# A change to a kernel

A Trainium2 kernel in Tile. Each change is traced through the code before it is run; then its result is given, and at the end why.

## The inputs

From the reference program:

~~~python
D_MODEL = 1024
BATCH = 1
SEQ = 512
DEPTH = 2
D_FF = 2816
RMS_EPS = 1e-6
HY_WIDTH = D_MODEL // 2
HY_ORDER = 2
HY_SHORT_CONV = 3
HY_EMB = 33
HY_BANDS = (HY_EMB - 1) // 2
HY_FILTER_HIDDEN = 64
HY_DECAY_TARGET = 1e-2
HY_FAST_DECAY = 0.3
HY_SLOW_DECAY = 1.5
HY_MOD_SHIFT = 0.05
HY_NORM_EPS = 1e-6
ATTN_GROUPS = ((128, 1), (512, 4), (2048, 16))
N_GROUPS = len(ATTN_GROUPS)
HEADS_PER_GROUP = 8
HEAD_DIM = 64
N_ATTN_HEADS = N_GROUPS * HEADS_PER_GROUP
ATTN_WIDTH = HEADS_PER_GROUP * HEAD_DIM
BAND = max(w // (2 * d) for (w, d) in ATTN_GROUPS)
N_BUCKETS = 32
BUCKET_MAX_EXACT = 8
BUCKET_MAX_DIST = 1024
NEG_INF = -1e30
RG_WIDTH = D_MODEL // 2
RG_BLOCKS = 8
RG_BLOCK = RG_WIDTH // RG_BLOCKS
RG_CONV = 4
RG_CONV_LEFT = 2
RG_C = 8.0
N_BRANCH = 3
HY_COLS = (HY_ORDER + 1) * HY_WIDTH
ATTN_QKV_COLS = 3 * N_ATTN_HEADS * HEAD_DIM
RG_COLS = 2 * RG_WIDTH
IN_COLS = HY_COLS + ATTN_QKV_COLS + RG_COLS
kernel_name = "hybrid_hyena_dilated_attn_rglru_macaron"
~~~

The reference program's inputs, by name, type and shape:

~~~text
x: float32 [1, 512, 1024]
ffn1_norm: float32 [2, 1024]
ffn1_wg: float32 [2, 1024, 2816]
ffn1_wu: float32 [2, 1024, 2816]
ffn1_wd: float32 [2, 2816, 1024]
mix_norm: float32 [2, 1024]
w_in: float32 [2, 1024, 7168]
hy_conv_w: float32 [2, 3, 1536]
hy_conv_b: float32 [2, 1536]
hy_w1: float32 [2, 33, 64]
hy_b1: float32 [2, 64]
hy_w2: float32 [2, 64, 64]
hy_b2: float32 [2, 64]
hy_w3: float32 [2, 64, 64]
hy_b3: float32 [2, 64]
hy_freq: float32 [2, 64]
hy_wout: float32 [2, 64, 2048]
hy_skip: float32 [2, 2, 512]
rel_bias: float32 [32, 24]
rg_conv_w: float32 [2, 4, 512]
rg_conv_b: float32 [2, 512]
rg_wa: float32 [2, 2, 8, 64, 64]
rg_ba: float32 [2, 2, 512]
rg_wx: float32 [2, 2, 8, 64, 64]
rg_bx: float32 [2, 2, 512]
rg_lambda: float32 [2, 2, 512]
w_gate: float32 [2, 1024, 3072]
b_gate: float32 [2, 3072]
w_proj_hy: float32 [2, 512, 1024]
w_proj_attn: float32 [2, 512, 1024]
w_proj_rg: float32 [2, 512, 1024]
w_out: float32 [2, 1024, 1024]
ffn2_norm: float32 [2, 1024]
ffn2_wg: float32 [2, 1024, 2816]
ffn2_wu: float32 [2, 1024, 2816]
ffn2_wd: float32 [2, 2816, 1024]
final_norm: float32 [1024]
~~~

## The kernel

This version passes the check below. Parts that the changes do not touch are left out, as marked.

~~~python
import math
from collections import deque
from contextlib import ExitStack
import concourse.bass as bass
import concourse.tile as tile
from concourse import mybir
from concourse._compat import with_exitstack
F32 = mybir.dt.float32
F32R = mybir.dt.float32r
AF = mybir.ActivationFunctionType
ALU = mybir.AluOpType
AX = mybir.AxisListType
DM, SEQ, DEPTH, DFF = 1024, 512, 2, 2816
HYW, RGW, ATW = 512, 512, 512
HY_COLS, QKV_COLS = 1536, 4608
N_BUCKETS, MAX_EXACT, MAX_DIST = 32, 8, 1024
NEG = -1e30
EPS = 1e-6
BW = (384, 256, 256)
NS = 34
HP = 20
F0, F1 = 0, 6
RF, RM = 1.35, 1.6
TWO_PI = 2.0 * math.pi
def shape_constants():
    import numpy as np
    f4 = np.float32
    def split(t):
        t = np.asarray(t, np.float64)
        def r12(v):
            m, e = np.frexp(v)
            return np.ldexp(np.rint(m * 4096.0) / 4096.0, e)
        hi = r12(t)
        return hi.astype(f4), r12(t - hi).astype(f4)
    c = {}
    c["ident"] = np.eye(128, dtype=f4)
    L = SEQ
# ... lines 38 to 51 left out
    hi, lo = split(fwd)
    c["fwd_hi"], c["fwd_lo"] = np.ascontiguousarray(hi), np.ascontiguousarray(lo)
    c["inv"] = np.ascontiguousarray((np.stack(cos + sin, axis=1) / 512.0).astype(f4))
    def bucket(rel):
        half = N_BUCKETS // 2
        n = abs(rel)
        nf = f4(max(n, 1))
        large = MAX_EXACT + int(f4(f4(np.log(f4(nf / f4(MAX_EXACT)))) / f4(math.log(MAX_DIST / MAX_EXACT)))
                                * f4(half - MAX_EXACT))
        return (half if rel > 0 else 0) + (n if n < MAX_EXACT else min(large, half - 1))
    for g in range(3):
        oh = np.zeros((N_BUCKETS, BW[g]), f4)
        mk = np.full((8, BW[g]), NEG, f4)
# ... lines 65 to 77 left out
VROWS = [
# ... lines 79 to 83 left out
def trunk(ctx: ExitStack, tc: tile.TileContext, A, out, depth=DEPTH):
    nc = tc.nc
    V, S, P, T = nc.vector, nc.scalar, nc.gpsimd, nc.tensor
    def pool(name, bufs, space=None):
        kw = {"space": space} if space is not None else {}
        return ctx.enter_context(tc.tile_pool(name=name, bufs=bufs, **kw))
    cp = pool("const", 1)
    sp = pool("slots", NS)
    tp = pool("tmp", 6)
    rp = pool("raw", 2)
    wp = pool("wts", 6)
    mp = pool("misc", 1)
    pm = pool("pmm", 3, bass.MemoryType.PSUM)
    px = pool("pst", 3, bass.MemoryType.PSUM)
    po = pool("pout", 2, bass.MemoryType.PSUM)
    dp = pool("dram", 1, bass.MemoryType.DRAM)
    def slot(name, dt=F32):
        return sp.tile([128, 2, 512], dt, tag="sl", name=name)
    def tmp(name, dt=F32):
        return tp.tile([128, 512], dt, tag="t", name=name)
    def mmps(name):
        return pm.tile([128, 512], F32, tag="mm", name=name)
    def stps(name):
        return px.tile([128, 512], F32, tag="st", name=name)
    def ops(name):
        return po.tile([128, 512], F32, tag="o", name=name)
    def flat(t):
        return t.rearrange("p a b -> p (a b)")
    def split(hi, lo, src):
        S.copy(hi, src)
        V.tensor_tensor(lo, src, hi.bitcast(F32), ALU.subtract)
    def timed(t):
        return t.rearrange("p (s r) -> p r s", r=4)
    def residues(t):
        return t.rearrange("p (r s) -> p r s", r=4)
    def mm3(ps, lh, ll, rh, rl, first, last):
        T.matmul(ps, lh, rh, start=first, stop=False)
        T.matmul(ps, lh, rl, start=False, stop=False)
        T.matmul(ps, ll, rh, start=False, stop=last)
    ident = cp.tile([128, 128], F32, name="ident")
    ones = cp.tile([128, 128], F32, name="ones")
    prog = []
    lanes, turn = [deque(), deque()], [0]
    alive = set()
    def main(fn, src=None, kc=4, cols=256):
        prog.append((fn, src, kc, cols, 0))
    def pump(n, lane=None):
        for _ in range(n):
# ... lines 132 to 134 left out
            while live:
# ... lines 136 to 140 left out
                except StopIteration:
                    alive.discard(q[0][0])
                    q.popleft()
                    live = [x for x in live if x]
            else:
                return
    def push(name, gen, lane=0):
        alive.add(name)
        lanes[lane].append((name, gen))
    def drain(name):
        while name in alive:
            pump(1, next(q for q in lanes if any(n == name for n, _ in q)))
    rate, credit = [1], [0]
    def run_prog():
# ... lines 155 to 157 left out
        def load(j):
            _, src, kc, cols, _ = prog[wsteps[j]]
            raw = rp.tile([128, 4, 256], F32, tag="raw", name="raw")
            nc.sync.dma_start(raw[:, :kc, :cols], src.rearrange("(k p) n -> p k n", p=128))
            raws[j] = raw
        def prep(j):
# ... lines 164 to 166 left out
            for k0 in range(0, kc, 2):
                kk = min(2, kc - k0)
                hi = wp.tile([128, 2, 256], F32R, tag="hi", name="whi")
                lo = wp.tile([128, 2, 256], F32R, tag="lo", name="wlo")
# ... lines 171 to 175 left out
        def ahead(n):
            while nxt_raw[0] < min(n, len(wsteps)):
                load(nxt_raw[0])
                nxt_raw[0] += 1
        def prepare(n):
            while nxt_prep[0] < min(n, len(wsteps)):
                prep(nxt_prep[0])
                nxt_prep[0] += 1
# ... lines 184 to 198 left out
        for i, (fn, src, kc, cols, _) in enumerate(prog):
# ... lines 200 to 210 left out
        pump(10 ** 6)
    def pair(W, X, evac, name):
        nk = W.shape[0] // 128
        st = {}
        for k0 in range(0, nk, 4):
            kc = min(4, nk - k0)
            def fn(w, k0=k0, kc=kc):
                if k0 == 0:
                    st["ps"] = [mmps(f"{name}{c}") for c in range(2)]
                xs = X()
                for c in range(2):
                    for k in range(kc):
                        hi, lo = w[k]
                        xh, xl = xs[k0 + k]
                        mm3(st["ps"][c], hi[:, c * 128:(c + 1) * 128], lo[:, c * 128:(c + 1) * 128],
                            xh, xl, k0 + k == 0, k0 + k == nk - 1)
                    if k0 + kc == nk:
                        with tc.high_priority(HP):
                            evac(c, st["ps"][c])
            main(fn, W[k0 * 128:(k0 + kc) * 128, :], kc)
    class Norm:
        def __init__(self, name, gcol):
            self.name, self.gcol = name, gcol
            self.xh, self.xl, self.x = [], [], []
            self.acc = mp.tile([128, 512], F32, tag="acc", name="acc")
# ... lines 236 to 250 left out
        def end(self):
            ps = stps("ssq")
            for b in range(4):
                T.matmul(ps[:, b:b + 1], self.acc[:, b * 128:b * 128 + 128], ones[:, 0:1], start=True, stop=True)
            s = mp.tile([128, 24], F32, tag="fv", name="fv")
            self.R = spread(rsqrt_cols(s, ps[:, 0:4]))
    def rsqrt_cols(s, total):
        a, q, r, t = (s[:, 8 + 4 * i:12 + 4 * i] for i in range(4))
        V.tensor_scalar(a, total, 1.0 / DM, EPS, ALU.mult, ALU.add)
        S.activation(q, a, AF.Sqrt)
        V.reciprocal(r, q)
        V.tensor_tensor(t, a, r, ALU.mult)
        V.tensor_tensor(t, t, r, ALU.mult)
        V.tensor_scalar(t, t, -0.5, 1.5, ALU.mult, ALU.add)
        V.tensor_tensor(r, r, t, ALU.mult)
        return r
    def spread(r):
        ps = stps("rb")
        dg = tmp("dg")
        for b in range(4):
            V.tensor_scalar(dg[:, b * 128:b * 128 + 128], ident, r[:, b:b + 1], None, ALU.mult)
            T.matmul(ps[:, b * 128:b * 128 + 128], ones, dg[:, b * 128:b * 128 + 128], start=True, stop=True)
        R = mp.tile([128, 512], F32, tag="R", name="R")
        S.copy(R, ps)
        return R
    vec, vcol = [], []
    def rows_to_cols(dst, src, n):
        raw = tmp("vraw")
        nc.sync.dma_start(raw[0:n, 0:128], src.rearrange("(a p) -> a p", p=128))
        ps = stps("vps")
        T.transpose(ps[:, 0:n], raw[0:n, 0:128], ident[0:n, 0:n])
        V.tensor_copy(dst, ps[:, 0:n])
    def load_vectors(ls, lead):
        for l in ls:
            cols = {}
            vt = cp.tile([128, 148], F32, name=f"vec{l}")
# ... lines 287 to 310 left out
    def vc(l, nm, i=0, n=1):
        o = vcol[l][nm] + i
        return vec[l][:, o:o + n]
    hs = []
    def h(k):
        return hs[k // 2][:, k % 2]
    nc.sync.dma_start(ident, A["ident"])
    P.memset(ones, 1.0)
    g0 = cp.tile([128, 8], F32, name="g0")
    xt = [slot(f"x{b}") for b in range(4)]
    def load_x(a):
        for b in range(4):
            nc.sync.dma_start(xt[b][:, a], A["x"][b::4, a * 512:a * 512 + 512])
        if a == 0:
            rows_to_cols(g0, A["ffn1_norm"][0], 8)
    state = {}
    class First:
        def __init__(self):
            self.gcol, self.x, self.cp = g0, [], []
            self.s = mp.tile([128, 24], F32, tag="fv", name="fv")
# ... lines 331 to 343 left out
        def copies(self):
            for k, ps in self.cp:
                (S.copy if k % 2 else V.tensor_copy)(h(k), ps)
            self.cp = []
        def squares(self, a):
            for b in range(4):
                junk = tmp("junk")
                S.activation(junk, xt[b][:, a], AF.Square, accum_out=self.s[:, a * 4 + b:a * 4 + b + 1])
        def end(self):
            s = self.s
            V.tensor_tensor(s[:, 0:4], s[:, 0:4], s[:, 4:8], ALU.add)
            self.R = spread(rsqrt_cols(s, s[:, 0:4]))
    state["norm"] = First()
    hyst = [dict() for _ in range(depth)]
    def ffn(l, which, next_norm):
        wg, wu, wd = A[f"ffn{which}_wg"][l], A[f"ffn{which}_wu"][l], A[f"ffn{which}_wd"][l]
        hid = []
        X = lambda: state["norm"].x
        for fp in range(DFF // 256):
            st = {}
            def ev_g(c, ps, st=st):
                t = tmp("silu")
                V.tensor_tensor(t, ps, state["norm"].R, ALU.mult)
                S.activation(t, t, AF.Silu)
                st[c] = t
            def ev_u(c, ps, st=st):
                if c == 0:
                    st["hi"], st["lo"] = slot("hidh", F32R), slot("hidl", F32R)
                t = tmp("up")
                V.tensor_tensor(t, ps, state["norm"].R, ALU.mult)
                V.tensor_tensor(t, t, st[c], ALU.mult)
                split(st["hi"][:, c], st["lo"][:, c], t)
                hid.append((st["hi"][:, c], st["lo"][:, c]))
            pair(wg[:, fp * 256:(fp + 1) * 256], X, ev_g, "g")
            pair(wu[:, fp * 256:(fp + 1) * 256], X, ev_u, "u")
            if which == 1 and fp == F0:
                main(lambda: (push("filter", hy_filter(l, hyst[l])), rate.__setitem__(0, RF)))
            if which == 1 and fp == F1:
                main(lambda: (drain("filter"), rate.__setitem__(0, 1)))
                if l == 0:
                    main(lambda: (push("bias", bias_rows()), push("vecs", load_vectors(range(1, depth), 4))))
        def begin():
            state["next"] = next_norm()
        if next_norm is None:
            down_tokens(wd, hid)
            return
        main(begin)
        for d in range(4):
            def ev_d(c, ps, d=d):
                k = 2 * d + c
                V.scalar_tensor_tensor(h(k), ps, 0.5, h(k), ALU.mult, ALU.add)
                state["next"].add(k, h(k))
            pair(wd[:, d * 256:(d + 1) * 256], lambda: hid, ev_d, "d")
        def end():
            hid.clear()
            state["next"].end()
            state["norm"] = state["next"]
        main(end)
    Dbias = [dp.tile([8, 128 * BW[g]], F32, name=f"dbias{g}") for g in range(3)]
    BO = (0, BW[0], BW[0] + BW[1])
    def bias_rows():
        rel = mp.tile([N_BUCKETS, 24], F32, tag="rel", name="rel")
        nc.gpsimd.dma_start(rel, A["rel_bias"])
        oh, mk = flat(slot("oh")), flat(slot("mk"))
        for g in range(3):
            cs = slice(BO[g], BO[g] + BW[g])
            nc.gpsimd.dma_start(oh[0:N_BUCKETS, cs], A[f"onehot{g}"])
            nc.gpsimd.dma_start(mk[0:8, cs], A[f"mask{g}"])
        for _ in range(4):
            yield
        for g in range(3):
            w, cs = BW[g], slice(BO[g], BO[g] + BW[g])
            ps = stps("bps")
            T.matmul(ps[0:8, 0:w], rel[:, g * 8:g * 8 + 8], oh[0:N_BUCKETS, cs], start=True, stop=True)
            V.tensor_tensor(mk[0:8, cs], mk[0:8, cs], ps[0:8, 0:w], ALU.add)
            wide = Dbias[g].rearrange("h (r w) -> h r w", w=w)
            for r0 in range(0, 128, 32):
                nc.gpsimd.dma_start(wide[:, r0:r0 + 32], mk[0:8, cs].unsqueeze(1).to_broadcast([8, 32, w]))
                yield
    Kd = dp.tile([2, 2, 2, 128, 1024], F32, name="kspec")
    MAGIC = 12582912.0
    C1 = 6.28125
    C2 = 0.0019350051879882812
    C3 = TWO_PI - C1 - C2
    def quarter(t):
        return t.rearrange("p a (x b) -> p (a x) b", b=256)
    def fwd_tables(neg):
        hi, lo = slot("fth", F32R), slot("ftl", F32R)
        r = {}
        for nm, t in (("hi", hi), ("lo", lo)):
            nc.gpsimd.dma_start(t.rearrange("p a (x b) -> p (a x) b", b=128), A[f"fwd_{nm}"][:, 0:8])
            tv = t.rearrange("p a (x b) -> p (a x) b", b=128)
            for q in range(8):
                r[nm, q] = tv[:, q]
        if neg:
            ng = slot("ftn", F32R)[:, 0].rearrange("p (x b) -> p x b", b=128)
            nc.gpsimd.dma_start(ng[:, 0:2], A["fwd_hi"][:, 8:10])
            nc.gpsimd.dma_start(ng[:, 2:4], A["fwd_lo"][:, 8:10])
            r["hi", 8], r["hi", 9], r["lo", 8], r["lo", 9] = ng[:, 0], ng[:, 1], ng[:, 2], ng[:, 3]
        return r
    def hy_filter(l, st):
        v4 = tmp("v4")
        for i, nm in enumerate(("hy_freq", "hy_b1", "hy_b2", "hy_b3")):
            nc.gpsimd.dma_start(v4[i:i + 1, 0:64], A[nm][l].unsqueeze(0))
        w = slot("hyw")[0:64, 0]
        nc.gpsimd.dma_start(w[0:33, 0:64], A["hy_w1"][l])
        nc.gpsimd.dma_start(w[:, 64:128], A["hy_w2"][l])
        nc.gpsimd.dma_start(w[:, 128:192], A["hy_w3"][l])
        zf = tmp("zf")
        nc.gpsimd.dma_start(zf[0:33, :], A["zfeat"])
        ps = stps("v4t")
        T.transpose(ps[0:64, 0:4], v4[0:4, 0:64], ident[0:4, 0:4])
        fb = mp.tile([64, 8], F32, tag="fb", name="fb")
# ... lines 457 to 460 left out
        for i in range(3):
            ps = stps("mlp")
            T.matmul(ps[0:64, :], w[0:kk, i * 64:(i + 1) * 64], src[0:kk, :], start=True, stop=True)
            pre = tmp("pre")[0:64, :]
            S.activation(pre, ps[0:64, :], AF.Identity, bias=fb[:, 4 + i:5 + i], scale=fb[:, 0:1])
            yield
            n = tmp("nn")[0:64, :]
            V.tensor_scalar(n, pre, 1.0 / TWO_PI, MAGIC, ALU.mult, ALU.add)
            V.tensor_scalar(n, n, MAGIC, None, ALU.subtract)
            for cc in (C1, C2, C3):
                V.scalar_tensor_tensor(pre, n, -cc, pre, ALU.mult, ALU.add)
            V.tensor_scalar(pre, pre, 3.1415925, -3.1415925, ALU.min, ALU.max)
            yield
            hd = tmp("hd")
            S.activation(hd[0:64, :], pre, AF.Sin)
            src, kk = hd, 64
            yield
        H = mp.tile([128, 512], F32R, tag="hdn", name="hdn")
        S.copy(H[0:64, :], src[0:64, :])
        V.tensor_tensor(H[64:128, :], src[0:64, :], H[0:64, :].bitcast(F32), ALU.subtract)
        ft = fwd_tables(True)
        nrm = cp.tile([128, 8], F32, name=f"nrm{l}")
        for o in range(2):
            for hf in range(2):
                wr, we, ws = tmp("wor"), tmp("woe"), slot("wo", F32R)
                wh, wl = ws[:, 0], ws[:, 1]
                wsrc = A["hy_wout"][l].rearrange("k (d o x) -> k d o x", d=2, o=2)[:, :, o, hf * 256:hf * 256 + 256]
                for q in range(2):
                    nc.gpsimd.dma_start(wr[q * 64:q * 64 + 64, :].rearrange("p (d x) -> p d x", d=2), wsrc)
                V.tensor_tensor(we[:, 0:256], wr[:, 0:256], wr[:, 256:512], ALU.add)
                V.tensor_tensor(we[:, 256:512], wr[:, 0:256], wr[:, 256:512], ALU.subtract)
                S.copy(wh, we)
                V.tensor_tensor(wl[0:64, :], we[0:64, :], wh[0:64, :].bitcast(F32), ALU.subtract)
                dec = slot("dec")
                dv = quarter(dec)
                nc.gpsimd.dma_start(dv, A["decay"][:, :, hf * 256:hf * 256 + 256])
                tt, ka = slot("kt"), slot("kabs")
                acc, t0, p02 = ka[:, 0], tt[:, 0], tt[:, 1]
                xp, xm = ops("xp"), ops("xm")
                yield
                def expand(r):
                    ps = stps("hps")
                    at = slice(128 * r, 128 * r + 128)
                    T.matmul(ps, H[:, at], wh, start=True, stop=False)
                    T.matmul(ps, H[0:64, at], wl[0:64, :], start=False, stop=True)
                    eo = tmp("eo")
                    V.tensor_tensor(eo.rearrange("p (d x) -> p d x", d=2), ps.rearrange("p (d x) -> p d x", d=2),
                                    dv[:, r].unsqueeze(1).to_broadcast([128, 2, 256]), ALU.mult)
                    if r == 0:
                        V.tensor_tensor(eo[0:1, 0:256], eo[0:1, 0:256], eo[0:1, 256:512], ALU.add)
                        V.tensor_scalar(eo[0:1, 0:256], eo[0:1, 0:256], 0.5, None, ALU.mult)
                        V.tensor_copy(eo[0:1, 256:512], eo[0:1, 0:256])
                    es = slot("eh", F32R)
                    split(es[:, 0], es[:, 1], eo)
                    ab = tmp("kab")
                    S.activation(ab, eo, AF.Abs)
                    if r == 0:
                        V.tensor_tensor(acc[:, 0:256], ab[:, 0:256], ab[:, 256:512], ALU.max)
                    else:
                        V.tensor_tensor(ab[:, 0:256], ab[:, 0:256], ab[:, 256:512], ALU.max)
                        V.tensor_tensor(acc[:, 0:256], acc[:, 0:256], ab[:, 0:256], ALU.add)
                    return es[:, 0], es[:, 1]
                def spectrum(r, eh, el):
                    def prod(ps, q, e, first, last):
                        x0 = 256 * e
                        mm3(ps, ft["hi", q], ft["lo", q], eh[:, x0:x0 + 256], el[:, x0:x0 + 256], first, last)
                    if r in (0, 2):
                        xps = stps("xe")
                        prod(xps[:, 0:256], r, 0, True, True)
                        prod(xps[:, 256:512], 4 + r, 1, True, True)
                        if r == 0:
                            S.copy(t0, xps)
                        else:
                            V.tensor_tensor(p02, t0, xps, ALU.add)
                            V.tensor_tensor(t0, t0, xps, ALU.subtract)
                    else:
                        a, z = r == 1, r == 3
                        prod(xp[:, 0:256], r, 0, a, False)
                        prod(xp[:, 256:512], 4 + r, 1, False, z)
                        prod(xm[:, 0:256], 5 if a else 9, 0, a, False)
                        prod(xm[:, 256:512], 1 if a else 8, 1, False, z)
# ... lines 542 to 566 left out
        st["invn"] = mp.tile([128, 8], F32, tag="invn", name="invn")
        V.reciprocal(st["invn"], nrm)
        st["skip"] = mp.tile([128, 8], F32, tag="skipn", name="skipn")
        V.tensor_tensor(st["skip"], vc(l, "hy_skip", 0, 8), nrm, ALU.mult)
        yield
    def hyena(l, st):
# ... lines 573 to 580 left out
        for o in range(2):
            for hf in range(2):
                K = [slot("kms"), slot("kps")]
# ... lines 584 to 611 left out
                ZM, ZP = slot("zm"), slot("zp")
                zmv, zpv = quarter(ZM), quarter(ZP)
                V.tensor_tensor(ZM[:, 0], p02, p13, ALU.add)
                V.tensor_tensor(ZP[:, 0], p02, p13, ALU.subtract)
                V.tensor_tensor(zmv[:, 2], m02[:, 0:256], m13[:, 256:512], ALU.subtract)
                V.tensor_tensor(zpv[:, 2], m02[:, 0:256], m13[:, 256:512], ALU.add)
                V.tensor_tensor(zmv[:, 3], m02[:, 256:512], m13[:, 0:256], ALU.add)
                V.tensor_tensor(zpv[:, 3], m02[:, 256:512], m13[:, 0:256], ALU.subtract)
                yield
                Y = []
                for i, Z in enumerate((ZM, ZP)):
# ... lines 623 to 627 left out
                    p1v, zv, yv = quarter(p1), quarter(Z), quarter(y)
                    V.tensor_tensor(yv[:, 0:2], p1v[:, 0:4:2], p1v[:, 1:4:2], ALU.subtract)
                    V.tensor_tensor(yv[:, 2:4], zv[:, 0:4:2], zv[:, 1:4:2], ALU.add)
                    Y.append(y)
                    yield
                UA, VA = slot("ua"), slot("va")
                V.tensor_tensor(flat(UA), flat(Y[0]), flat(Y[1]), ALU.add)
                V.tensor_tensor(flat(VA), flat(Y[0]), flat(Y[1]), ALU.subtract)
                WA, WB = slot("wa"), slot("wb")
                uv, vv, wav, wbv = quarter(UA), quarter(VA), quarter(WA), quarter(WB)
                V.tensor_tensor(wav[:, 0:2], uv[:, 0:4:2], uv[:, 1:4:2], ALU.add)
                V.tensor_tensor(wav[:, 2:4], uv[:, 0:4:2], uv[:, 1:4:2], ALU.subtract)
                V.tensor_tensor(wbv[:, 0:2], vv[:, 0:4:2], vv[:, 3:0:-2], ALU.add)
                V.tensor_tensor(wbv[:, 2:4], vv[:, 0:4:2], vv[:, 3:0:-2], ALU.subtract)
                yield
                W = [(wav[:, 0], wav[:, 1]), (wbv[:, 0], wbv[:, 3]), (wav[:, 2], wav[:, 3]), (wbv[:, 2], wbv[:, 1])]
                while f"g{o}" not in st:
                    yield
                yield
                for jj in range(2):
                    j = 2 * hf + jj
                    ps = ops("yc")
                    for r in range(4):
                        T.matmul(ps[:, r * 128:r * 128 + 128], W[r][0][:, jj * 128:jj * 128 + 128], iv[:, r],
                                 start=True, stop=False)
                        T.matmul(ps[:, r * 128:r * 128 + 128], W[r][1][:, jj * 128:jj * 128 + 128], iv[:, 4 + r],
                                 start=False, stop=True)
                    t = tmp("yt")
                    V.scalar_tensor_tensor(t, z[j], st["skip"][:, o * 4 + j:o * 4 + j + 1], ps, ALU.mult, ALU.add)
                    V.scalar_tensor_tensor(z[j], t, st["invn"][:, o * 4 + j:o * 4 + j + 1], st[f"g{o}"][j],
                                           ALU.mult, ALU.mult)
                    if o == 1:
                        if jj == 0:
                            yh, yl = slot("yah", F32R), slot("yal", F32R)
                        split(yh[:, jj], yl[:, jj], z[j])
                        st.setdefault("y", []).append((yh[:, jj], yl[:, jj]))
                    yield
    def rg(l, st):
        GC = math.sqrt(2.0 / math.pi)
        lam = vc(l, "rg_lambda", 0, 8)
        sm = mp.tile([128, 49], F32, tag="rgs", name="rgs")
        qs = sm[:, 48:49]
        al, e, s_, s2, ac, n4, p4 = (sm[:, 8 * i:8 * i + 8] for i in (0, 1, 2, 3, 4, 0, 1))
        S.activation(al, lam, AF.Abs)
        S.activation(e, al, AF.Exp, scale=-1.0)
        V.tensor_scalar(ac, e, 2.0, None, ALU.add)
        V.reciprocal(ac, ac)
# ... lines 675 to 687 left out
        for j in range(4):
            if j % 2 == 0:
                xs, hs_, ls_ = slot("xc"), slot("xch", F32R), slot("xcl", F32R)
            c = xs[:, j % 2]
            wcol = lambda k: vc(l, "rg_conv_w", 4 * k + j)
            S.activation(c, x[j], AF.Identity, bias=vc(l, "rg_conv_b", j), scale=wcol(2))
            V.scalar_tensor_tensor(c[:, 2:], x[j][:, :-2], wcol(0), c[:, 2:], ALU.mult, ALU.add)
            V.scalar_tensor_tensor(c[:, 1:], x[j][:, :-1], wcol(1), c[:, 1:], ALU.mult, ALU.add)
            V.scalar_tensor_tensor(c[:, :-1], x[j][:, 1:], wcol(3), c[:, :-1], ALU.mult, ALU.add)
            split(hs_[:, j % 2], ls_[:, j % 2], c)
            xc.append(c)
            xh.append(hs_[:, j % 2])
            xl.append(ls_[:, j % 2])
            yield
        for j in range(4):
            sq = tmp("gsq")
            S.activation(sq, g[j], AF.Square)
            V.tensor_scalar(sq, sq, 0.044715 * GC, GC, ALU.mult, ALU.add)
            V.tensor_tensor(sq, sq, g[j], ALU.mult)
            S.activation(sq, sq, AF.Tanh)
            V.scalar_tensor_tensor(g[j], sq, 1.0, g[j], ALU.add, ALU.mult)
            yield
        hf = []
        ys = []
        def done(j, gx):
            if j % 2 == 0:
                ys.append((slot("ych", F32R), slot("ycl", F32R)))
            yh, yl = (t[:, j % 2] for t in ys[-1])
            split(residues(yh), residues(yl), timed(gx[j]))
            st.setdefault("y", []).append((yh, yl))
        for d in range(2):
            raw, wh, wl = slot("rgw"), slot("rgwh", F32R), slot("rgwl", F32R)
            P.memset(raw, 0.0)
            for q, nm in enumerate(("rg_wa", "rg_wx")):
                src = A[nm][l, d].rearrange("(j h) i o -> h i j o", h=2)
                for hh in range(2):
                    nc.gpsimd.dma_start(raw[hh * 64:hh * 64 + 64, q].rearrange("p (j o) -> p j o", o=128)
                                      [:, :, hh * 64:hh * 64 + 64], src[hh])
            split(wh, wl, raw)
            yield
            aa, qq, gx, qqs, gxs = [], [], [], [], []
            for j in range(4):
                if j % 2 == 0:
                    sa, sq_, sg = slot("aa"), slot("qq"), slot("gx")
                    qqs.append(sq_)
                    gxs.append(sg)
                a, q_, gx_ = sa[:, j % 2], sq_[:, j % 2], sg[:, j % 2]
                psr, psi = stps("psr"), stps("psi")
                w0 = slice(j * 128, j * 128 + 128)
                mm3(psr, wh[:, 0, w0], wl[:, 0, w0], xh[j], xl[j], True, True)
                mm3(psi, wh[:, 1, w0], wl[:, 1, w0], xh[j], xl[j], True, True)
                i = d * 4 + j
                tr, ti = tmp("tr"), tmp("ti")
                S.activation(tr, psr, AF.Tanh, bias=vc(l, "rg_ba", i), scale=0.5)
                S.activation(ti, psi, AF.Tanh, bias=vc(l, "rg_bx", i), scale=0.5)
                S.activation(a, tr, AF.Exp, bias=n4[:, i:i + 1], scale=n4[:, i:i + 1])
                S.activation(tr, tr, AF.Tanh, bias=p4[:, i:i + 1], scale=p4[:, i:i + 1])
                S.activation(q_, a, AF.Square)
                V.scalar_tensor_tensor(q_, q_, 1.0, tr, ALU.add, ALU.mult)
                V.scalar_tensor_tensor(gx_, ti, 1.0, xc[j], ALU.add, ALU.mult)
                aa.append(a)
                qq.append(q_)
                gx.append(gx_)
                yield
            V.tensor_scalar(qs, tr[:, 0:1], 0.0, 0.25, ALU.mult, ALU.add)
            for j in range(4):
                if j % 2 == 0:
                    q2, g2 = qqs[j // 2], gxs[j // 2]
                    S.activation(q2, q2, AF.Sqrt, scale=qs)
                    V.tensor_tensor(g2, g2, q2, ALU.mult)
                if d == 0:
                    V.tensor_tensor_scan(qq[j], aa[j], gx[j], 0.0, ALU.mult, ALU.add)
                    hf.append(qq[j])
                else:
                    V.tensor_tensor_scan(qq[j][:, ::-1], aa[j][:, ::-1], gx[j][:, ::-1], 0.0, ALU.mult, ALU.add)
                    V.tensor_tensor(gx[j], hf[j], qq[j], ALU.add)
                    V.scalar_tensor_tensor(gx[j], gx[j], 0.5, g[j], ALU.mult, ALU.mult)
                    if j > 0:
                        done(j - 1, gx)
                    if j == 3:
                        yield
                        done(3, gx)
                yield
    Vt = [cp.tile([128, 4, 2, 192], F32, name=f"vt{g}") for g in range(3)]
    def attn(l, qd, st):
        q, k = st["q"], st["k"]
        mst = mp.tile([128, 48], F32, tag="mst", bufs=2, name="mst")
        P0s, P12s = [], []
        for hh in range(4):
            c, rows = hh // 2, slice(64 * (hh % 2), 64 * (hh % 2) + 64)
            hd = qd * 4 + hh
            bt = flat(slot("bias"))
            def toep(dst, g, start, n, m):
                w = BW[g] - 1
                nc.gpsimd.dma_start(dst, Dbias[g][hd, start:start + n * w].rearrange("(p w) -> p w", w=w)[:, 0:m])
            toep(bt[:, 0:256], 0, 127, 128, 256)
            toep(bt[0:64, 256:384], 0, 191, 64, 128)
            toep(bt[64:128, 256:384], 0, 127, 64, 128)
            toep(bt[:, 384:512], 1, 127, 128, 128)
            toep(bt[:, 512:640], 2, 127, 128, 128)
            p0s, p12s = slot("p0"), slot("p12")
            p0 = flat(p0s)
            def score(ps, g, qt, kt):
                if g == 0:
                    T.matmul(ps, q[0][c][:, hh % 2, qt], k[0][c][:, hh % 2, kt], start=True, stop=False)
                    T.matmul(ps, q[0][c][rows, hh % 2, qt], st["kl"][rows, c, kt], start=False, stop=True)
                    return
                T.matmul(ps, q[g][c][rows, qt], k[g][c][rows, kt], start=True, stop=True)
            def addmax(dst, ps, b, g, blk):
                i = (g * 4 + blk) * 4 + hh
                V.tensor_tensor_reduce(dst, ps, b, 1.0, -3e38, ALU.add, ALU.max, mst[:, i:i + 1])
            ps = stps("s0")
            for j in (1, 2):
                score(ps[:, 256 * j - 256:256 * j], 0, slice(128 * j - 64, 128 * j + 64), slice(128 * j - 128, 128 * j + 128))
            for j in (1, 2):
                addmax(p0[:, 256 * j - 256:256 * j], ps[:, 256 * j - 256:256 * j], bt[:, 0:256], 0, j)
            ps = stps("s1")
            score(ps[:, 0:256], 0, slice(320, 448), slice(256, 512))
            score(ps[:, 256:384], 0, slice(384, 512), slice(384, 512))
            score(ps[0:64, 256:384], 0, slice(0, 64), slice(0, 128))
            addmax(p0[:, 512:768], ps[:, 0:256], bt[:, 0:256], 0, 3)
            addmax(p0[:, 768:896], ps[:, 256:384], bt[:, 256:384], 0, 0)
            yield
            for g in (1, 2):
                ps = stps("s2")
                for r in range(4):
                    score(ps[:, 128 * r:128 * r + 128], g, slice(128 * r, 128 * r + 128), slice(128 * r, 128 * r + 128))
                for r in range(4):
                    addmax(p12s[:, g - 1, 128 * r:128 * r + 128], ps[:, 128 * r:128 * r + 128],
# ... lines 817 to 837 left out
        ps = stps("mb")
# ... lines 839 to 847 left out
        ngm = mp.tile([128, 32], F32, tag="ngm", bufs=2, name="ngm")
        S.activation(ngm, ps[:, 0:32], AF.Copy, scale=-1.0)
        yield
        for hh in range(4):
            c = hh // 2
            p0, p12 = P0s[hh], P12s[hh]
            def ex(t, g, blk):
                i = (min(g, 1) * 4 + blk) * 4 + hh
                S.activation(t, t, AF.Exp, bias=ngm[:, i:i + 1])
# ... lines 857 to 865 left out
            for g in (1, 2):
                ps = stps("tp")
                for r in range(4):
                    T.transpose(ps[:, 128 * r:128 * r + 128], p12[:, g - 1, 128 * r:128 * r + 128], ident)
                (S.copy if g == 1 else V.tensor_copy)(t12[:, g - 1], ps)
            yield
            ps = stps("tp0")
            T.transpose(ps[:, 0:64], p0[0:64, 768:896], ident[0:64, 0:64])
            for i in range(3):
                T.transpose(ps[:, 64 + 128 * i:192 + 128 * i], p0[:, 128 * i:128 * i + 128], ident)
            S.copy(t0[:, 0:448], ps[:, 0:448])
            ps = stps("tp1")
            for i in range(3):
# ... lines 879 to 882 left out
            o = ops("pv")
            lo = 64 * (hh % 2)
            for g in (1, 2):
                for r in range(4):
                    T.matmul(o[:, r::4], Vt[g][:, r, c, lo:lo + 128], t12[:, g - 1, 128 * r:128 * r + 128],
                             start=(g == 1 and r == 0), stop=False)
            for b, (a0, a1, w0) in enumerate(((0, 192, 0), (192, 448, 64), (448, 704, 192), (704, 896, 320))):
                T.matmul(o[:, w0:w0 + a1 - a0], Vt[0][:, b, c, lo:lo + 128], t0[:, a0:a1], start=False, stop=(b == 3))
            if hh % 2 == 0:
                dy = slot("dy")
                den, yt = dy[:, 0], dy[:, 1]
                if c == 0:
                    yh, yl = slot("ybh", F32R), slot("ybl", F32R)
                S.copy(den[0:64, :], o[64:128, :])
                V.tensor_copy(yt[0:64, :], o[0:64, :])
            else:
                S.copy(den[64:128, :], o[0:64, :])
                V.tensor_copy(yt[64:128, :], o[64:128, :])
                V.reciprocal(den, den)
                V.tensor_tensor(yt, yt, den, ALU.mult)
                split(residues(yh[:, c]), residues(yl[:, c]), timed(yt))
                st.setdefault("y", []).append((yh[:, c], yl[:, c]))
            yield
    hd_ = dp.tile([4, 128, 1024], F32, name="hspill")
    def mixer(l, next_norm):
        W = A["w_in"][l]
        X = lambda: state["norm"].x
        R = lambda: state["norm"].R
        srg, shy = {}, hyst[l]
        sat = [dict(), dict()]
        def begin():
            for i in range(4):
                nc.sync.dma_start(hd_[i], flat(hs[i]))
            push("xn", normed())
        main(begin)
        xn = []
        XN = lambda: xn
        def normed():
            nm = state["norm"]
            for k in range(8):
                if k % 2 == 0:
                    a, b = slot("nh", F32R), slot("nl", F32R)
                t = tmp("xn")
                V.scalar_tensor_tensor(t, h(k), nm.gcol[:, k:k + 1], nm.R, ALU.mult, ALU.mult)
                split(a[:, k % 2], b[:, k % 2], t)
                xn.append((a[:, k % 2], b[:, k % 2]))
                if k % 2:
                    yield
            del hs[:]
        def keep(st, key, n, scale=None):
            def ev(c, ps):
                lst = st.setdefault("_" + key, [])
                if c == 0:
                    st["_s"] = slot(key)
                t = st["_s"][:, c]
                if scale is None:
                    V.tensor_tensor(timed(t), residues(ps), residues(R()), ALU.mult)
                else:
                    S.activation(t, ps, AF.Copy, scale=scale)
                lst.append(t)
                if len(lst) == n:
                    st[key] = lst
            return ev
        c0 = HY_COLS + QKV_COLS
        for key, o in (("rx", 0), ("rgate", 512)):
            ev = keep(srg, key, 4)
            for i in range(2):
                pair(W[:, c0 + o + i * 256:c0 + o + i * 256 + 256], X, ev, key)
        main(lambda: drain("xn"))
        main(lambda: push("rg", rg(l, srg)))
        main(lambda: rate.__setitem__(0, RM))
        def local(st, key, c, ps):
            if c == 0:
                st[key][0] = []
                if key == "k":
                    st["kl"] = slot("kl", F32R)
            t = slot(key + "s", F32R)
            for hd in range(2):
                a, b = slice(64 * hd, 64 * hd + 64), slice(64 - 64 * hd, 128 - 64 * hd)
                x, ta, tb = residues(ps[a, :]), timed(t[a, hd]), timed(t[b, hd])
                if key == "q":
                    S.activation(ta, x, AF.Copy, scale=0.125)
                    V.scalar_tensor_tensor(tb, x, 0.125, ta.bitcast(F32), ALU.mult, ALU.subtract)
                else:
                    S.copy(ta, x)
                    S.copy(tb, x)
                    V.tensor_tensor(timed(st["kl"][a, c]), x, ta.bitcast(F32), ALU.subtract)
            st[key][0].append(t)
        vt = []
        def values(c, ps):
            if c == 0:
                vt.append(slot("vt"))
            S.copy(timed(vt[0][:, c]), residues(ps))
            if c == 1:
                push("values", turn(vt.pop()), 1)
        def turn(t):
            yield
            for c in range(2):
                pt = stps("vT")
                for b in range(4):
                    T.transpose(pt[:, b * 128:b * 128 + 128], t[:, c, b * 128:b * 128 + 128], ident)
                V.tensor_copy(Vt[0][:, :, c].rearrange("p b (x d) -> p b x d", d=64)[:, :, 0:3:2],
                              pt.rearrange("p (b x d) -> p b x d", b=4, d=64))
            yield
        def quad(qd):
            st = sat[qd]
            st["q"], st["k"] = [None] * 3, [None] * 3
            for g in range(3):
                for key, o, sc in (("q", 0, 0.125), ("k", 1536, 1.0)):
                    d = {}
                    ev0 = keep(d, key, 2, sc)
                    def ev(c, ps, ev0=ev0, d=d, key=key, g=g):
                        if g == 0:
                            local(st, key, c, ps)
                            return
                        ev0(c, ps)
                        if c == 1:
                            st[key][g] = d[key]
                    base = HY_COLS + o + g * 512 + qd * 256
                    pair(W[:, base:base + 256], XN, ev, key)
                base = HY_COLS + 3072 + g * 512 + qd * 256
                if g == 0:
                    pair(W[:, base:base + 256], XN, values, "v")
                    continue
                pv = {}
                for kb in range(2):
                    def fn(w, kb=kb, g=g, pv=pv):
                        if kb == 0:
                            pv["ps"] = [mmps("v0"), mmps("v1")]
                        for bank in range(2):
                            ps = pv["ps"][bank]
                            for b2 in range(2):
                                b = bank * 2 + b2
                                tok = slice(128 * b, 128 * b + 128)
                                for kk in range(4):
                                    xh, xl = xn[kb * 4 + kk]
                                    wh, wl = w[kk]
                                    reg = ps[:, b2 * 256:b2 * 256 + 256]
                                    T.matmul(reg, xh[:, tok], wh, start=(kb == 0 and b2 == 0 and kk == 0), stop=False)
                                    T.matmul(reg, xh[:, tok], wl, start=False, stop=False)
                                    T.matmul(reg, xl[:, tok], wh, start=False, stop=(kb == 1 and b2 == 1 and kk == 3))
                            if kb == 1:
                                for b2 in range(2):
                                    b = bank * 2 + b2
                                    S.copy(
                                        Vt[g][:, b].rearrange("p a (x d) -> p a x d", d=64)[:, :, 0:3:2],
                                        ps[:, b2 * 256:b2 * 256 + 256].rearrange("p (a x d) -> p a x d", a=2, d=64))
                    main(fn, W[kb * 512:kb * 512 + 512, base:base + 256], 4)
            main(lambda: push(f"attn{qd}", attn(l, qd, st), 1))
        merged = []
        def gateproj(br, wname, ylist, dname, last):
            for dpi in range(4):
                st = {}
                def ev_gate(c, ps, st=st, dpi=dpi):
                    t = tmp("gz")
                    S.activation(t, ps, AF.Tanh, bias=vc(l, "b_gate", br * 8 + dpi * 2 + c), scale=0.5)
                    st[c] = t
# ... lines 1040 to 1059 left out
                pair(A[wname][l][:, dpi * 256:dpi * 256 + 256], ylist, ev_proj, "pj")
        def conv_in(key, tile0):
            d = shy
            for i in range(2):
                def ev(c, ps, i=i):
                    j = 2 * i + c
                    if c == 0:
                        d["_c"] = slot(key)
                    t = d["_c"][:, c]
                    u = ps
                    w = [vc(l, "hy_conv_w", 12 * k + tile0 + j) for k in range(3)] + [vc(l, "hy_conv_b", tile0 + j)]
                    S.activation(t, u, AF.Identity, bias=w[3], scale=w[1])
                    for to, of, wk in ((slice(128, 512), slice(0, 384), 0), (slice(1, 128), slice(384, 511), 0),
                                       (slice(0, 384), slice(128, 512), 2), (slice(384, 511), slice(1, 128), 2)):
                        V.scalar_tensor_tensor(t[:, to], u[:, of], w[wk], t[:, to], ALU.mult, ALU.add)
                    lst = d.setdefault("_" + key, [])
                    lst.append(t)
                    if len(lst) == 4:
                        d[key] = lst
# ... lines 1079 to 1090 left out
        def begin_out():
            for i in range(4):
                t = slot("hre")
                nc.sync.dma_start(flat(t), hd_[i])
                hs.append(t)
            state["next"] = next_norm()
        main(begin_out)
        for d in range(4):
            def ev_o(c, ps, d=d):
                k = 2 * d + c
                V.scalar_tensor_tensor(h(k), ps, 0.5, h(k), ALU.mult, ALU.add)
                state["next"].add(k, h(k))
            pair(A["w_out"][l][:, d * 256:(d + 1) * 256], lambda: state["mx"], ev_o, "wo")
        def end():
            state["next"].end()
            state["norm"] = state["next"]
            del state["mx"]
            rate[0] = 1
        main(end)
    ht = []
    def to_tokens():
        for b in range(4):
            ht.append(slot(f"ht{b}"))
        for a in range(2):
            for b in range(4):
                ps = stps("hT")
                for kk in range(4):
                    T.transpose(ps[:, kk * 128:kk * 128 + 128], h(4 * a + kk)[:, b * 128:b * 128 + 128], ident)
                (S.copy if b % 2 else V.tensor_copy)(ht[b][:, a], ps)
                yield
        del hs[:]
    def down_tokens(wd, hid):
        f = {}
        nk = DFF // 128
        def begin():
            drain("ht")
            f["gain"] = slot("gain")
            nc.sync.dma_start(flat(f["gain"]), A["final_norm"].unsqueeze(0).to_broadcast([128, DM]))
            f["s"] = mp.tile([128, 48], F32, tag="mst", bufs=2, name="fs")
            S.activation(f["s"][:, 47:48], ones[:, 0:1], AF.Sqrt)
# ... lines 1131 to 1163 left out
                        st["ps"] = [mmps("y0"), stps("y1"), mmps("y2"), stps("y3")]
# ... lines 1165 to 1197 left out
_INS = ['x', 'ffn1_norm', 'ffn1_wg', 'ffn1_wu', 'ffn1_wd', 'mix_norm', 'w_in', 'hy_conv_w', 'hy_conv_b',
# ... lines 1199 to 1201 left out
def kernel(**inputs):
# ... lines 1203 to 1209 left out
    def add(name, a):
        arrays[f"in_{name}"] = a
        aps[name] = nc.dram_tensor(f"in_{name}", a.shape, _mybir.dt.from_np(a.dtype), kind="ExternalInput").ap()
# ... lines 1213 to 1219 left out
    o = nc.dram_tensor("out_0", (SEQ, DM), _mybir.dt.float32, kind="ExternalOutput").ap()
# ... lines 1221 to 1225 left out
~~~

## The check

Each version is built for the chip and then run in the instruction-level simulator with its race detector on. The run must end, and the outputs must be finite and agree with the reference within bounds. A version can fail by a data race, a semaphore race, a deadlock, NaN or inf, wrong values, a read of memory that it has not written, or a refusal by the build. The simulator fills memory that was never written with NaN and refuses most reads of bytes that still belong to an earlier tile. Tile gives a tile its slot at its first write; tiles of one tag take their slots in the order in which the code first writes them, while other ready work may be reordered; a deadlock over slots is found when the kernel is built. The race detector takes semaphore waits and drains, with what follows from them, as order. Queue order serves between TensorE's matmuls and transposes, except in the row-tile case below; on another engine it does not order a compute instruction's write after an earlier compute instruction's read, whatever the distance. It also counts as data races, when nothing orders them, two engines on one PSUM bank and 32-partition quadrant, reads included; two matmuls from different row tiles of one tiling mode into one bank and quadrant; and two Pool instructions in which different Q7 cores both read or both write the same 16 partitions, the cores being counted from each operand's start partition. A wait on an engine's compute instruction covers its earlier compute instructions. Most reads of SBUF or PSUM bytes last written under another tensor's name are refused, padding included.

## Change 1, to the kernel above

~~~diff
--- before.py
+++ after.py
@@ -112,10 +112,14 @@
     def split(hi, lo, src):
         S.copy(hi, src)
         V.tensor_tensor(lo, src, hi.bitcast(F32), ALU.subtract)
-    def timed(t):
+    def by_residue(t):
         return t.rearrange("p (s r) -> p r s", r=4)
     def residues(t):
         return t.rearrange("p (r s) -> p r s", r=4)
+    def by_time(t):
+        return t.rearrange("p (r s) -> p s r", r=4)
+    def times(t):
+        return t.rearrange("p (s r) -> p s r", r=4)
     def mm3(ps, lh, ll, rh, rl, first, last):
         T.matmul(ps, lh, rh, start=first, stop=False)
         T.matmul(ps, lh, rl, start=False, stop=False)
@@ -409,7 +413,7 @@
             cs = slice(BO[g], BO[g] + BW[g])
             nc.gpsimd.dma_start(oh[0:N_BUCKETS, cs], A[f"onehot{g}"])
             nc.gpsimd.dma_start(mk[0:8, cs], A[f"mask{g}"])
-        for _ in range(4):
+        for _ in range(3):
             yield
         for g in range(3):
             w, cs = BW[g], slice(BO[g], BO[g] + BW[g])
@@ -417,8 +421,10 @@
             T.matmul(ps[0:8, 0:w], rel[:, g * 8:g * 8 + 8], oh[0:N_BUCKETS, cs], start=True, stop=True)
             V.tensor_tensor(mk[0:8, cs], mk[0:8, cs], ps[0:8, 0:w], ALU.add)
             wide = Dbias[g].rearrange("h (r w) -> h r w", w=w)
-            for r0 in range(0, 128, 32):
-                nc.gpsimd.dma_start(wide[:, r0:r0 + 32], mk[0:8, cs].unsqueeze(1).to_broadcast([8, 32, w]))
+            for r0 in range(0, 128, 16):
+                row = tmp("row")[0:8, 0:w]
+                V.tensor_copy(row, mk[0:8, cs])
+                nc.gpsimd.dma_start(wide[:, r0:r0 + 16], row.unsqueeze(1).to_broadcast([8, 16, w]))
                 yield
     Kd = dp.tile([2, 2, 2, 128, 1024], F32, name="kspec")
     MAGIC = 12582912.0
@@ -490,7 +496,7 @@
                 V.tensor_tensor(we[:, 0:256], wr[:, 0:256], wr[:, 256:512], ALU.add)
                 V.tensor_tensor(we[:, 256:512], wr[:, 0:256], wr[:, 256:512], ALU.subtract)
                 S.copy(wh, we)
-                V.tensor_tensor(wl[0:64, :], we[0:64, :], wh[0:64, :].bitcast(F32), ALU.subtract)
+                V.tensor_tensor(wl, we, wh.bitcast(F32), ALU.subtract)
                 dec = slot("dec")
                 dv = quarter(dec)
                 nc.gpsimd.dma_start(dv, A["decay"][:, :, hf * 256:hf * 256 + 256])
@@ -502,7 +508,7 @@
                     ps = stps("hps")
                     at = slice(128 * r, 128 * r + 128)
                     T.matmul(ps, H[:, at], wh, start=True, stop=False)
-                    T.matmul(ps, H[0:64, at], wl[0:64, :], start=False, stop=True)
+                    T.matmul(ps, H[:, at], wl, start=False, stop=True)
                     eo = tmp("eo")
                     V.tensor_tensor(eo.rearrange("p (d x) -> p d x", d=2), ps.rearrange("p (d x) -> p d x", d=2),
                                     dv[:, r].unsqueeze(1).to_broadcast([128, 2, 256]), ALU.mult)
@@ -713,7 +719,7 @@
             if j % 2 == 0:
                 ys.append((slot("ych", F32R), slot("ycl", F32R)))
             yh, yl = (t[:, j % 2] for t in ys[-1])
-            split(residues(yh), residues(yl), timed(gx[j]))
+            split(residues(yh), residues(yl), by_residue(gx[j]))
             st.setdefault("y", []).append((yh, yl))
         for d in range(2):
             raw, wh, wl = slot("rgw"), slot("rgwh", F32R), slot("rgwl", F32R)
@@ -774,7 +780,7 @@
         mst = mp.tile([128, 48], F32, tag="mst", bufs=2, name="mst")
         P0s, P12s = [], []
         for hh in range(4):
-            c, rows = hh // 2, slice(64 * (hh % 2), 64 * (hh % 2) + 64)
+            c = hh // 2
             hd = qd * 4 + hh
             bt = flat(slot("bias"))
             def toep(dst, g, start, n, m):
@@ -788,11 +794,7 @@
             p0s, p12s = slot("p0"), slot("p12")
             p0 = flat(p0s)
             def score(ps, g, qt, kt):
-                if g == 0:
-                    T.matmul(ps, q[0][c][:, hh % 2, qt], k[0][c][:, hh % 2, kt], start=True, stop=False)
-                    T.matmul(ps, q[0][c][rows, hh % 2, qt], st["kl"][rows, c, kt], start=False, stop=True)
-                    return
-                T.matmul(ps, q[g][c][rows, qt], k[g][c][rows, kt], start=True, stop=True)
+                T.matmul(ps, q[g][c][:, hh % 2, qt], k[g][:, c, kt], start=True, stop=True)
             def addmax(dst, ps, b, g, blk):
                 i = (g * 4 + blk) * 4 + hh
                 V.tensor_tensor_reduce(dst, ps, b, 1.0, -3e38, ALU.add, ALU.max, mst[:, i:i + 1])
@@ -900,7 +902,7 @@
                 V.tensor_copy(yt[64:128, :], o[64:128, :])
                 V.reciprocal(den, den)
                 V.tensor_tensor(yt, yt, den, ALU.mult)
-                split(residues(yh[:, c]), residues(yl[:, c]), timed(yt))
+                split(residues(yh[:, c]), residues(yl[:, c]), by_residue(yt))
                 st.setdefault("y", []).append((yh[:, c], yl[:, c]))
             yield
     hd_ = dp.tile([4, 128, 1024], F32, name="hspill")
@@ -908,11 +910,13 @@
         W = A["w_in"][l]
         X = lambda: state["norm"].x
         R = lambda: state["norm"].R
-        srg, shy = {}, hyst[l]
+        srg, shy, rt = {}, hyst[l], []
         sat = [dict(), dict()]
         def begin():
             for i in range(4):
                 nc.sync.dma_start(hd_[i], flat(hs[i]))
+            rt.append(mp.tile([128, 512], F32, tag="hdn", name="Rt"))
+            S.copy(times(rt[0]), by_time(R()))
             push("xn", normed())
         main(begin)
         xn = []
@@ -936,7 +940,7 @@
                     st["_s"] = slot(key)
                 t = st["_s"][:, c]
                 if scale is None:
-                    V.tensor_tensor(timed(t), residues(ps), residues(R()), ALU.mult)
+                    V.tensor_tensor(times(t), by_time(ps), times(rt[0]), ALU.mult)
                 else:
                     S.activation(t, ps, AF.Copy, scale=scale)
                 lst.append(t)
@@ -951,28 +955,31 @@
         main(lambda: drain("xn"))
         main(lambda: push("rg", rg(l, srg)))
         main(lambda: rate.__setitem__(0, RM))
-        def local(st, key, c, ps):
+        def apart(st, g, c, ps):
             if c == 0:
-                st[key][0] = []
-                if key == "k":
-                    st["kl"] = slot("kl", F32R)
-            t = slot(key + "s", F32R)
+                st["q"][g] = []
+            t = slot("qz")
             for hd in range(2):
                 a, b = slice(64 * hd, 64 * hd + 64), slice(64 - 64 * hd, 128 - 64 * hd)
-                x, ta, tb = residues(ps[a, :]), timed(t[a, hd]), timed(t[b, hd])
-                if key == "q":
-                    S.activation(ta, x, AF.Copy, scale=0.125)
-                    V.scalar_tensor_tensor(tb, x, 0.125, ta.bitcast(F32), ALU.mult, ALU.subtract)
+                P.memset(t[b, hd], 0.0)
+                if g == 0:
+                    S.activation(times(t[a, hd]), by_time(ps[a, :]), AF.Copy, scale=0.125)
                 else:
-                    S.copy(ta, x)
-                    S.copy(tb, x)
-                    V.tensor_tensor(timed(st["kl"][a, c]), x, ta.bitcast(F32), ALU.subtract)
-            st[key][0].append(t)
+                    S.activation(t[a, hd], ps[a, :], AF.Copy, scale=0.125)
+            st["q"][g].append(t)
+        def together(st, g, c, ps):
+            if c == 0:
+                st["k"][g] = slot("k")
+            t = st["k"][g][:, c]
+            if g == 0:
+                S.copy(times(t), by_time(ps))
+            else:
+                S.copy(t, ps)
         vt = []
         def values(c, ps):
             if c == 0:
                 vt.append(slot("vt"))
-            S.copy(timed(vt[0][:, c]), residues(ps))
+            S.copy(times(vt[0][:, c]), by_time(ps))
             if c == 1:
                 push("values", turn(vt.pop()), 1)
         def turn(t):
@@ -988,18 +995,9 @@
             st = sat[qd]
             st["q"], st["k"] = [None] * 3, [None] * 3
             for g in range(3):
-                for key, o, sc in (("q", 0, 0.125), ("k", 1536, 1.0)):
-                    d = {}
-                    ev0 = keep(d, key, 2, sc)
-                    def ev(c, ps, ev0=ev0, d=d, key=key, g=g):
-                        if g == 0:
-                            local(st, key, c, ps)
-                            return
-                        ev0(c, ps)
-                        if c == 1:
-                            st[key][g] = d[key]
+                for key, o, put in (("q", 0, apart), ("k", 1536, together)):
                     base = HY_COLS + o + g * 512 + qd * 256
-                    pair(W[:, base:base + 256], XN, ev, key)
+                    pair(W[:, base:base + 256], XN, lambda c, ps, put=put, g=g: put(st, g, c, ps), key)
                 base = HY_COLS + 3072 + g * 512 + qd * 256
                 if g == 0:
                     pair(W[:, base:base + 256], XN, values, "v")
~~~

### Trace

1. The hunks, in order.
- Views: `timed` becomes `by_residue`; `by_time` and `times` are new.
- `bias_rows`: 3 leading yields instead of 4. Each group now has 8 copies into `tmp("row")` (tag "t", 6 bufs) and 8 DMAs of 16 rows, where it had 4 DMAs of 32.
- `hy_filter`: `wl` is written on 128 partitions, and the second `hps` matmul uses K=128.
- `done` and the attention output only follow the rename.
- `score`: one fp32 matmul with `q[g][c][:, hh % 2, qt]` and `k[g][:, c, kt]`; `rows` and `kl` go.
- `mixer`: `Rt` in `mp`, tag "hdn"; `keep` reads `rt[0]`.
- `local` is replaced by `apart` and `together`; `values` gets new views; the `quad` loop is rewritten.

2. Do the new views permute the same way? The old code set `timed(t)` at (r,s), element 4s+r, from `residues(ps)` at (r,s), element 128r+s. The new `times(t)` at (s,r) is element 4s+r, and `by_time(ps)` at (s,r) is element 128r+s. For r=1, s=2, element 6 takes element 129 in both forms; for r=3, s=127, 511 takes 511. `by_residue` is the old `timed` body verbatim. The values are unchanged. Left-out lines of `hyena` and `attn` are not visible, so whether they use an old name cannot be read from print.

3. `Rt`: `S.copy(times(rt[0]), by_time(R()))` writes all 512 columns of 128 partitions before `keep` reads `times(rt[0])`. `begin` is a `main` step ahead of the "rx" pairs, and `rt[0]` is looked up when the evacuation runs. `state["norm"].R` was set by the `end` of ffn1. Position 4s+r of `Rt` holds R[128r+s], the factor formerly taken from `residues(R())`.

4. Can the "hdn" tag, with one buffer, lock up? First writes are H(0), Rt(0), H(1), Rt(1). H(0) is finished by `main(lambda: (drain("filter"), ...))` inside ffn1, before the mixer's `begin`. Rt(0) is last read by the rgate evacuations, and H(1) is first written in layer 1's ffn1. The lifetimes are disjoint in code order. Both tiles are [128, 512] of 4 bytes, so space does not grow, and each is written in full under its own name.

5. `bias_rows` counts. Calls 1 to 3 reach the leading yields; DMAs 1 to 24 come at calls 4 to 27, where the old code ended at call 16. Rows: r0 = 0, 16, ..., 112, with 16 each, cover 128. `row` is [8, 384] or [8, 256], inside a [128, 512] tile, and the copy writes exactly what the DMA reads. Are all `Dbias` writes traced before `attn` reads them? "bias" and "xn" are both in lane 0, and `drain("xn")` pumps that lane from its head until "xn" is gone, so bias has ended before the quads push `attn`. That order closes the DRAM question.

6. Slots while `oh` and `mk` live longer (NS=34). The pacing lines of `pump` and `run_prog` are left out; one call per step is taken from `rate` = 1. The push follows fp=6. Counts in ffn1 of layer 0 are h 4, x 8 (8 chunks, hi and lo, two per slot, taken from the shape of `X()`), and hid 2 per fp. At fp=9's `ev_u`: 4 + 8 + 20 + 2 = 34, which fits exactly. At fp=10's `ev_u`: hid is 22, and the sum looks like 36. Does it deadlock?

7. Correction to the 36: `ev_u` is called only in the step with k0=4, which reads `xs[k0 + k]`, that is xs[4..7]. The chunks xs[0..3] had their last read in the k0=0 step of the same pair. So 4 x slots are live there: 4 + 4 + 22 + 2 = 32. In the down projection x is dead: d=0 gives 4 + 22 + 2 + 2 = 30, and by d=1's evacuation the 27 calls needed have been made. Even with both still live, d=1 gives 32 and d=2 gives 34. The margin is thin at fp=9 but holds.

8. Tag "t": `row` dies at its DMA. Beside it are two `silu` tiles and one `up`: 4 of 6. There is no cycle in code order.

9. `hps`: H[0:64] is the hi part and H[64:128] the lo part; `we` has both halves, since `wr` is loaded for q=0 and q=1. The second product becomes (hi + lo)·wl. `V.tensor_tensor(wl, we, wh.bitcast(F32), ALU.subtract)` writes every row the matmul reads. This adds a small correct term.

10. `apart`: for hd=0, zeros go to partitions 64..127 and ACT writes 0..63 of `t[:, 0]`; for hd=1 the halves swap in `t[:, 1]`. The whole slot is written, so no NaN reaches the K=128 matmul. Do the Pool memsets clash across Q7 cores? The two start at 64 and 0 and write disjoint partitions and columns. Against the earlier `P.memset(raw, 0.0)`, the same bytes meet only through slot reuse, which waits for the ACT and DVE readers that themselves waited on that memset; the Q7 rule goes by partitions, not bytes, so this does not answer it for that pair. Memory is SBUF, which Pool may write.

11. `together` writes each half of a slot in full, in time order for g=0 and stored order otherwise. `apart` makes the same distinction, so q and k agree. With q zero on the other head's 64 rows and k finite there, the K=128 product is that head's score. The scale 0.125 stays on q alone. fp32 operands were already used in `score` for g=1 and 2.

12. PSUM. In s1, `score(ps[:, 256:384], ...)` is followed by `score(ps[0:64, 256:384], ...)`; both are start and stop, so the later overwrites partitions 0..63. The Trainium skill (PSUM page) says `first_mm` clears bits, not data, so neighbouring columns keep their scores. All score matmuls now have K=128, so the old 64-row tiles go. The evacuations of q and k are read by ACT alone, which removes the former ACT and DVE pair on one bank.

13. Quad slots, cumulative after q0, k0, q1, k1, q2, k2: old 2, 5, 6, 7, 8, 9; new 2, 3, 5, 6, 8, 9. The new count never exceeds the old. Release is no later: after c=0 three q slots go, where two slots (q and k) went. The lambda binds `put` and `g` as defaults and is called as `evac(c, ps)`; the `st` lists are filled before `main(lambda: push(f"attn{qd}", ...))`.

14. Weighing. No certain fault was found. The largest risk is slot pressure from the longer bias job, closed at fp=10 by `xs[k0 + k]` reading only the upper four chunks. The riskiest new access is the K=128 read of `qz`, closed by `P.memset(t[b, hd], 0.0)`. What remains is unseen pacing, unseen names and that Q7 pair. The forecast is a pass; a slot deadlock would be the likeliest miss.

Verdict before the run: it passes the check (chance of passing: 77 in 100).

### Result

The version passed the check. It also gave the right result on a Trainium2 chip.

## Why change 1 passed

A near version deadlocked:

~~~text
DeadlockException: Deadlock detected!
Tile zm_6988 (needed by I-6990, InstTensorTensor from kernel.py::620) is waiting for a slot of tag 'sl' of pool 'slots' (bufs=34); all of that tag's slots are held by fth_5248, ftl_5249, g1_5562, g1_5681, invt_5252, k_6973, kl_6639, kl_6661, kms_6859, kps_6860, ks_6638, ks_6660, mrg_5858, mrg_6007, mrg_6187, mrg_6364, nh_3557, nh_3604, nh_3650, nh_3697, nl_3558, nl_3605, nl_3651, nl_3698, qs_6536, qs_6553, qz_6837, qz_6854, v_5022, v_5165, x0_6915, x0_6933, ybh_5830, ybl_5831.
[cut]
~~~

From that version to this one (the hunks that bear on the fault; one other is left out):

~~~diff
--- before.py
+++ after.py
@@ -796,9 +795,5 @@
             p0 = flat(p0s)
             def score(ps, g, qt, kt):
-                if g == 0:
-                    T.matmul(ps, q[0][c][:, hh % 2, qt], k[0][c][:, hh % 2, kt], start=True, stop=False)
-                    T.matmul(ps, q[0][c][:, hh % 2, qt], st["kl"][c][:, hh % 2, kt], start=False, stop=True)
-                    return
-                T.matmul(ps, q[g][c][:, hh % 2, qt], k[g][c][:, kt], start=True, stop=True)
+                T.matmul(ps, q[g][c][:, hh % 2, qt], k[g][:, c, kt], start=True, stop=True)
             def addmax(dst, ps, b, g, blk):
                 i = (g * 4 + blk) * 4 + hh
@@ -961,24 +956,4 @@
         main(lambda: push("rg", rg(l, srg)))
         main(lambda: rate.__setitem__(0, RM))
-        def local(st, key, c, ps):
-            if c == 0:
-                st[key][0] = []
-                if key == "k":
-                    st["kl"] = []
-            t = slot(key + "s", F32R)
-            if key == "k":
-                st["kl"].append(slot("kl", F32R))
-            for hd in range(2):
-                a, b = slice(64 * hd, 64 * hd + 64), slice(64 - 64 * hd, 128 - 64 * hd)
-                x, ta, tb = by_time(ps[a, :]), times(t[a, hd]), times(t[b, hd])
-                if key == "q":
-                    S.activation(ta, x, AF.Copy, scale=0.125)
-                    V.scalar_tensor_tensor(tb, x, 0.125, ta.bitcast(F32), ALU.mult, ALU.subtract)
-                else:
-                    S.copy(ta, x)
-                    S.copy(tb, x)
-                    for rows in (a, b):
-                        V.tensor_tensor(times(st["kl"][-1][rows, hd]), x, ta.bitcast(F32), ALU.subtract)
-            st[key][0].append(t)
         def apart(st, g, c, ps):
             if c == 0:
@@ -988,6 +963,17 @@
                 a, b = slice(64 * hd, 64 * hd + 64), slice(64 - 64 * hd, 128 - 64 * hd)
                 P.memset(t[b, hd], 0.0)
-                S.activation(t[a, hd], ps[a, :], AF.Copy, scale=0.125)
+                if g == 0:
+                    S.activation(times(t[a, hd]), by_time(ps[a, :]), AF.Copy, scale=0.125)
+                else:
+                    S.activation(t[a, hd], ps[a, :], AF.Copy, scale=0.125)
             st["q"][g].append(t)
+        def together(st, g, c, ps):
+            if c == 0:
+                st["k"][g] = slot("k")
+            t = st["k"][g][:, c]
+            if g == 0:
+                S.copy(times(t), by_time(ps))
+            else:
+                S.copy(t, ps)
         vt = []
         def values(c, ps):
@@ -1010,19 +996,7 @@
             st["q"], st["k"] = [None] * 3, [None] * 3
             for g in range(3):
-                for key, o, sc in (("q", 0, 0.125), ("k", 1536, 1.0)):
-                    d = {}
-                    ev0 = keep(d, key, 2, sc)
-                    def ev(c, ps, ev0=ev0, d=d, key=key, g=g):
-                        if g == 0:
-                            local(st, key, c, ps)
-                            return
-                        if key == "q":
-                            apart(st, g, c, ps)
-                            return
-                        ev0(c, ps)
-                        if c == 1:
-                            st[key][g] = d[key]
+                for key, o, put in (("q", 0, apart), ("k", 1536, together)):
                     base = HY_COLS + o + g * 512 + qd * 256
-                    pair(W[:, base:base + 256], XN, ev, key)
+                    pair(W[:, base:base + 256], XN, lambda c, ps, put=put, g=g: put(st, g, c, ps), key)
                 base = HY_COLS + 3072 + g * 512 + qd * 256
                 if g == 0:
~~~

The weak place is the 34-buffer tag "sl" while the `hyena` generator overlaps the evacuations of a quad. It holds because `st["k"][g] = slot("k")` takes one k slot for both c, and `score` is one matmul with no `kl`.

After q0, k0, q1, k1, q2, k2 a quad holds 2, 3, 5, 6, 8, 9 slots here, against 2, 5, 6, 7, 8, 9 in the passing kernel.

The near version's `local` took a `qs` per c, then a `ks` and a `kl` per c, and `apart` added a `qz` per c: 2, 6, 8, 9, 11, 12. Its message lists all 34 holders, 9 of them from the quad: two `qs`, two `ks`, two `kl`, two `qz`, one `k`. That is its state after k1, when `zm` needs a slot. The same point here would hold 6 quad slots, 31 in all, if the rest is unchanged (not run).

The rule, from the message: when all slots of its tag are held, a tile waits until a holder is released, and building fails when none can be. One hunk between the two versions is not printed; its share is not isolated by a run.

The trace in hindsight. The forecast was right. Step 13 decides it: its counts of 2, 3, 5, 6, 8, 9 against 2, 5, 6, 7, 8, 9 recount correctly, and the near version's 2, 6, 8, 9, 11, 12 shows what they exclude. Step 14 ranked the longer bias job highest instead; the near message shows the `hyena` and quad overlap breaking.

Step 2 has a false example: for r=1, s=2 the target 4s+r is element 9 and the source 128r+s is element 130, not 6 and 129. Its conclusion that both forms permute the same way stands. 

Steps 5 to 7 rested on left-out lines of `pump`, `run_prog` and `add`, and step 6 assumed one call per step. The result settles the doubts over slots and unseen names for this build, and the chip's right result covers the values. The exact fit of 34 at fp=9 is not confirmed by any printed count.

To carry over. When a change restages operands in a tag shared with concurrently pumped generators, count slots after each evacuation in the old and new code, not only at the end; a transient excess can deadlock while building.
